# A change to a kernel

A Trainium2 kernel in raw Bass. Each change is traced through the code before it is run; then its result is given, and at the end why.

## The inputs

From the reference program:

~~~python
D_MODEL = 1024
BATCH = 1
SEQ = 512
DEPTH = 1
D_CONV = D_MODEL
CONV_WIDTH = 3
MLA_HEADS = 8
QK_NOPE = 128
QK_ROPE = 64
V_HEAD = 128
Q_LORA = 256
KV_LORA = 128
ROPE_THETA = 10000.0
Q_BLOCK = 128
MEM_LEN = 256
MEM_HEADS = 4
MEM_HEAD_DIM = D_MODEL // MEM_HEADS
N_EXPERTS = 16
EXPERT_FF = 1024
CAPACITY_FACTOR = 2
EPS = 1e-6
IN_COLS = 3 * D_CONV + Q_LORA + KV_LORA + QK_ROPE + 2 * D_MODEL
CHUNK = 64
N_META = 16
POOL_WIDTH = 512
POOL_GROUPS = 4
POOL_GROUP_DIM = POOL_WIDTH // POOL_GROUPS
POOL_WINDOWS = (2, 4, 8, 16)
GLA_HEADS = 4
GLA_DK = 64
GLA_DV = 128
GLA_KEY = GLA_HEADS * GLA_DK
GLA_VAL = GLA_HEADS * GLA_DV
GLA_GATE_RANK = 16
GLA_TAU = 16.0
D_FF = 4 * D_MODEL
IN_SIZES = (POOL_WIDTH, GLA_KEY, GLA_KEY, GLA_VAL, GLA_VAL, GLA_GATE_RANK, D_MODEL, D_MODEL)
N_IN = sum(IN_SIZES)
IN_SPLITS = [int(s) for s in np.cumsum(IN_SIZES)[:-1]]
_drawn_inputs = setup_inputs
def setup_inputs(seed=0):
    out = dict(first_inputs(seed))
    for name, value in second_inputs(seed + 1).items():
        if name != "x":
            out[name + "_2"] = value
    return out
def setup_inputs(seed=0):
    import zlib
    import numpy as np
    out = dict(_drawn_inputs(seed))
    spreads = {}
    factors = {'conv_b': 3.412,
     'q_norm_g': 8.0,
     'kv_norm_g': 8.0,
     'b_gate': 6.712,
     'norm_mem_g': 8.0,
     'norm_memkv_g': 8.0,
     'norm_moe_g': 3.392,
     'b_gate_2': 4.665,
     'gla_norm_2': 4.116}
    for name, (base, spread) in spreads.items():
        noise = np.random.default_rng([zlib.crc32(name.encode()), seed]).standard_normal(out[name].shape)
        drawn = base * np.exp(spread * noise) if base else spread * noise
        out[name] = __import__('jax').numpy.asarray(drawn.astype(out[name].dtype))
    for name, factor in factors.items():
        out[name] = (out[name] * factor).astype(out[name].dtype)
    return out
~~~

## The kernel

This version passes the check below. Parts that the changes do not touch are left out, as marked.

~~~python
from contextlib import ExitStack
import concourse.bass as bass
from concourse import mybir
import numpy as np
F32 = mybir.dt.float32
F32R = mybir.dt.float32r
I32 = mybir.dt.int32
ALU = mybir.AluOpType
ACT = mybir.ActivationFunctionType
AX_X = mybir.AxisListType.X
P = 128
D = 1024
KT = D // P
S = 512
TT = S // P
# ... lines 16 to 25 left out
EXPERTS = 16
CAP = 2 * S // EXPERTS
EPAIRS = EXPERTS // 2
# ... lines 29 to 48 left out
STREAM = [("conv", 12), ("lat", 2), ("glog", 8), ("conv_out", 4), ("mla_out", 4), ("mix_out", 4),
          ("memkv", 8), ("memq", 4), ("mem_out", 4), ("zk", 1), ("zlr", 1),
          ("zq", 1), ("zv", 2), ("za", 2), ("zr", 2), ("zga", 4), ("pool_out", 2), ("zgb", 4),
          ("gla_out", 2), ("w_out", 4), ("ffn", 8 * NFF)]
U0 = {}
_at = 0
for _name, _n in STREAM:
# ... lines 56 to 61 stand in the diff
X_BASE["ffn"] = X_BASE["mix2"] + KT
X_BASE["fin2"] = X_BASE["ffn"] + KT * NFF
NORMS = ["mix1", "mem", "moe", "fin1", "mix2", "ffn", "fin2"]
SPLIT_NORMS = ["mix1", "mem", "mix2", "ffn"]
HN_NORMS = ["mix1", "mem", "moe", "mix2", "ffn"]
Z = {}
for _name in (["k0", "k1", "k2", "k3", "lr0", "lr1", "q0", "q1", "v0", "v1", "vm0", "v2", "v3", "vm1"]
# ... lines 69 to 72 left out
class Marks:
    def __init__(self, sem):
        self.sem, self.count, self.at, self.loop, self.off = sem, 0, {}, None, 0
        self.tile, self.banks = None, {}
    def mark(self, ins, label):
        ins.then_inc(self.sem, 1)
        self.banks[label] = self.tile
        if self.loop is None:
            self.count += 1
            self.at[label] = (self.count, None)
        else:
            self.off += 1
            self.at.setdefault(label, (self.off, self.loop))
# ... lines 86 to 95 left out
def build(nc, t, out):
    with ExitStack() as ctx:
        base = 16512
        arena = ctx.enter_context(nc.sbuf_tensor("arena", [P, 53200], F32))
        def place(name, shape, dtype, offset):
            return nc.alloc_sbuf_tensor_at(name, shape, dtype, offset=offset)
        at = [base]
        def fixed(name, shape, dtype=F32):
            size = int(np.prod(shape[1:])) * 4
            h = place(name, shape, dtype, at[0])
            at[0] += (size + 31) // 32 * 32
            return h
        raw = fixed("raw", [P, RAW, 8 * UC])
        ew_at = at[0]
        w_hi01 = fixed("w_hi01", [P, 2, 8 * UC], F32R)
        w_lo01 = fixed("w_lo01", [P, 2, 8 * UC], F32R)
# ... lines 112 to 118 stand in the diff
        t_at = at[0]
        T = fixed("T", [P, 2, S])
        std_at = at[0]
# ... lines 122 to 130 left out
        gs = fixed("gs", [P, 2, 2])
        std_t = fixed("std_t", [P, TT])
        rstd_t = fixed("rstd_t", [P, TT])
        de = fixed("de", [P, 2, 8])
        R = at[0]
        assert R + 108 * 1024 <= base + 53200 * 4, (R, base + 53200 * 4)
        K = 1024
# ... lines 138 to 176 left out
        TK_hi = place("TK_hi", [P, TT, D], F32R, R + 32 * K)
        TK_lo = place("TK_lo", [P, TT, D], F32R, R + 48 * K)
        sq_fin1 = place("sq_fin1", [P, 4, S], F32, R + 32 * K)
        HF = place("HF", [P, KT, S], F32, R + 64 * K)
# ... lines 181 to 187 stand in the diff
        aff = place("aff", [P, TT, EXPERTS], F32, R + 106 * K + 768)
# ... lines 189 to 195 stand in the diff
        OT = place("OT", [P, 2, S], F32R, std_at)
        H2_hi = place("H2_hi", [P, KT, TOK], F32R, R)
        H2_lo = place("H2_lo", [P, KT, TOK], F32R, R + KT * TOK * 4)
# ... lines 199 to 203 left out
        def second(name, shape, dtype=F32):
            h = place(name, shape, dtype, b2[0])
            b2[0] += int(np.prod(shape[1:])) * 4
# ... lines 207 to 244 left out
        bank = [ctx.enter_context(nc.psum_tensor(f"bank{i}", [P, S], F32)) for i in range(8)]
        def sem(name):
            return ctx.enter_context(nc.semaphore(name))
# ... lines 248 to 266 left out
        x_ready = sem("x_ready")
# ... lines 268 to 316 left out
        router_in = sem("router_in")
        tk_hi_ready = sem("tk_hi_ready")
        tk_lo_ready = sem("tk_lo_ready")
# ... lines 320 to 326 stand in the diff
        xt_ready = sem("xt_ready")
        ot_ready = sem("ot_ready")
        gs_ready = sem("gs_ready")
# ... lines 330 to 332 left out
        xg_ready = sem("xg_ready")
# ... lines 334 to 375 left out
        marks = Marks(pe_done)
# ... lines 377 to 391 left out
            return ew_c[:, s - 10, :] if s < 14 else ew_d[:, s - 14, :]
        def gate_banks(p):
# ... lines 394 to 399 stand in the diff
            return ap.rearrange("p (k n) -> p k n", k=k)
        @block.tensor
        def _(pe):
            mark = marks.mark
            pending = [None] * NB
            n_tile = [0]
            def tile(free):
                b = n_tile[0] % NB
                n_tile[0] += 1
                if pending[b] is not None:
                    pe.wait_ge(*pending[b])
                pending[b] = free
                marks.tile = bank[b]
                return bank[b]
# ... lines 414 to 418 left out
            def mm3(o, lhs, rhs, first, last):
                pe.matmul(o, lhs[0], rhs[0], start=first, stop=False)
                pe.matmul(o, lhs[0], rhs[1], start=False, stop=False)
                return pe.matmul(o, lhs[1], rhs[0], start=False, stop=last)
            def unit(u, kt=8):
                pe.wait_ge(w_lo_ready, u + 1)
                return [dense(w_slot(u, h), kt) for h in (True, False)]
# ... lines 426 to 446 left out
            H = [H_hi, H_lo]
# ... lines 448 to 582 left out
            for h in range(MHEADS):
                if h + 1 < MHEADS:
                    mem_scores(h + 1)
                for j in range(2):
                    o = tile((mpt_1 if j else mpt_0, h + 1))
                    for i in range(TT):
                        pe.wait_ge(mp_ready, 4 * h + i + 1)
                        ins = pe.transpose(o[:, i * P:(i + 1) * P], mp[:, h % 2, i, j * P:(j + 1) * P], ident[:, :])
                    mark(ins, ("mpt", h, j))
                for i in range(2):
                    o = tile((mo_lo_ready, 2 * h + i + 1))
                    for j in range(2):
                        pe.wait_ge(mpt_1 if j else mpt_0, h + 1)
# ... lines 596 to 602 stand in the diff
                    for tt in range(TT):
# ... lines 604 to 650 stand in the diff
                    for tt in range(TT):
                        for part in (TK_hi, TK_lo):
# ... lines 653 to 670 stand in the diff
                                           SG[:, q * 256 + j:(q + 1) * 256:2], ident[:, :])
                    mark(ins, ("xg", p, half))
            def expert_step(p, w, q, lhs, acc):
# ... lines 674 to 693 left out
            def scatter(p, ms):
                for m in ms:
# ... lines 696 to 698 left out
                    if m >= 4:
                        pe.wait_ge(x_ready, 8 * p + 16 + m - 4 + 1)
                    o = bank[4 + m % 4]
                    marks.tile = o
# ... lines 703 to 706 left out
            pe.wait_ge(tk_hi_ready, 8)
            pe.wait_ge(tk_lo_ready, 8)
            pe.wait_ge(pos_ready, 1)
# ... lines 710 to 719 stand in the diff
                for q in range(4):
                    expert_step(p, 1, q, XG, up_banks(p))
                if p:
# ... lines 723 to 730 left out
                if p + 1 < EPAIRS:
# ... lines 732 to 771 left out
            for c in range(2):
                u = U0["zv"] + c
                w = unit(u)
                for j in range(2):
                    o = tile((z_copied, Z[f"v{2 * c + j}"]))
                    for i in range(2):
                        tt = 2 * j + i
# ... lines 779 to 820 left out
            for j in range(2):
                o = tile((kdt_ready, j + 1))
                for a in range(2):
                    tt = 2 * j + a
# ... lines 825 to 894 left out
        def done(eng, label, it=0):
            eng.wait_ge(pe_done, marks.value(label, it))
            return marks.banks.get(label)
        @block.scalar
        def _(act):
# ... lines 900 to 906 left out
            def squares(name, ms=range(KT)):
                n = NORMS.index(name)
                for m in ms:
                    if m >= 4:
                        act.wait_ge(acc_ready, 6 * n + m - 3)
                    if name == "mix1":
                        act.wait_ge(x_in[m // 2], 16)
                    else:
                        act.wait_ge(x_ready, X_BASE[name] + m + 1)
                    act.activation(sq_of(name)[:, (m - 1) % 3 + 1 if m else 0, :], X[:, m, :], ACT.Square).then_inc(sq_ready, 1)
# ... lines 917 to 919 left out
            def his(name, ms=range(KT), dst=H_hi):
                n = HN_NORMS.index(name)
                for m in ms:
                    act.wait_ge(hn_ready, 8 * n + m + 1)
                    act.activation(dst[:, m, :], T[:, m % 2, :], ACT.Copy).then_inc(h_hi_ready, 1)
# ... lines 925 to 935 left out
            act.activation(meta_hi[:, :, :], meta[:, :, :], ACT.Copy).then_inc(meta_hi_ready, 1)
            for i in range(4):
                u = U0["conv"] + 3 * i
                for m in (2 * i, 2 * i + 1):
# ... lines 940 to 942 left out
                    act.activation(V[:, m % 2, 1:S + 1], o[:, :], ACT.Copy).then_inc(xc_copied, 1)
                split_hi(u + 2)
                split_hi(u + 3)
                for m in (2 * i, 2 * i + 1):
                    act.wait_ge(conv_c_ready, m + 1)
                    act.activation(C_hi[:, m, :], T[:, m % 2, :], ACT.Copy).then_inc(c_hi_ready, 1)
                split_hi(u + 4)
            for m, dst in enumerate([cqn[:, 0, :], cqn[:, 1, :], ckvn[:, :], kr[:, :]]):
# ... lines 951 to 953 left out
                act.activation(dst, o[:, :], ACT.Copy).then_inc(lat_copied, 1)
# ... lines 955 to 957 left out
            for m, src in enumerate([cqn[:, 0, :], cqn[:, 1, :], ckvn[:, :]]):
                act.activation(sq[:, m, :], src, ACT.Square).then_inc(lat_sq_ready, 1)
# ... lines 960 to 976 left out
            def heads(it):
                def copy(label, dst, s):
                    o = done(act, label, it)
                    src = o if label != "qrope" else bank[5]
                    act.activation(dst, src[:, :], ACT.Copy).then_inc(s, 1)
# ... lines 982 to 1007 left out
            for i in range(4):
                for m in (2 * i, 2 * i + 1):
                    act.wait_ge(m_ready, m + 1)
                    act.activation(H_hi[:, m, :], G1[:, m, :], ACT.Copy).then_inc(m_hi_ready, 1)
# ... lines 1012 to 1016 left out
            for i in range(4):
                for k in (2 * i, 2 * i + 1):
                    act.wait_ge(mem_n_ready, k + 1)
                    act.activation(MM_hi[:, k, :], memx[:, k, :], ACT.Copy).then_inc(mem_hi_ready, 1)
                split_hi(U0["mix_out"] + i + 2)
            squares("mem")
            for i in range(8):
                for j in range(2):
# ... lines 1025 to 1030 left out
                    act.activation(dst, o[:, 0:UC], ACT.Copy).then_inc(mkv_ready, 1)
# ... lines 1032 to 1037 left out
            for i in range(4):
                for m in (2 * i, 2 * i + 1):
                    o = done(act, ("mq", m))
                    act.activation(mq[:, m, :], o[:, :], ACT.Copy).then_inc(mq_ready, 1)
                split_hi(U0["memq"] + i + 2)
            def mem_exps(h):
                for i in range(TT):
# ... lines 1045 to 1048 left out
                    o = marks.banks[("msc", h, i // 2)]
# ... lines 1050 to 1053 left out
            for h in range(MHEADS):
# ... lines 1055 to 1057 left out
                act.activation(mpt[:, 0, :], o[:, :], ACT.Copy).then_inc(mpt_0, 1)
                for i in range(2):
                    o = done(act, ("mpv", h, i))
# ... lines 1061 to 1078 stand in the diff
                    done(act, ("gather", p, half))
                    act.activation(SG[:, half * S:(half + 1) * S], bank[4 + half][:, :], ACT.Copy,
                                   scale=gs[:, p % 2, 1:2]).then_inc(xt_ready, 1)
            def featured(p):
                for half in range(2):
                    done(act, ("xg", p, half))
                    act.activation(XG[:, 4 * half:4 * half + 4, :],
                                   bank[4 + half][:, :].rearrange("p (a b) -> p a b", a=4), ACT.Copy).then_inc(xg_ready, 1)
            gathered(0)
            featured(0)
            for p in range(EPAIRS):
# ... lines 1090 to 1092 left out
                for half in range(2):
                    done(act, ("at", p, half))
                    act.activation(AT[:, 4 * half:4 * half + 4, :],
                                   up_banks(p)[half][:, :].rearrange("p (a b) -> p a b", a=4), ACT.Copy).then_inc(at_ready, 1)
# ... lines 1097 to 1102 left out
                for half in range(2):
                    act.activation(YO_hi[:, half * S:(half + 1) * S], gate_banks(p)[half][:, :], ACT.Copy,
                                   scale=gs[:, p % 2, 0:1]).then_inc(yo_hi_ready, 1)
            squares("fin1")
            root("fin1")
            act.activation(H2_hi[:, :, 0:META], meta_hi[:, :, :].bitcast(F32), ACT.Copy).then_inc(meta2_ready, 1)
            act.wait_ge(meta_lo_ready, 1)
            act.activation(H2_lo[:, :, 0:META], meta_lo[:, :, :].bitcast(F32), ACT.Copy).then_inc(meta2_ready, 1)
# ... lines 1111 to 1153 left out
            for g in range(4):
                o = done(act, ("pmix", g))
                act.activation(PH_hi[:, g, :], o[:, :], ACT.Copy, scale=vec("pool_scale_2", g)).then_inc(ph_hi_ready, 1)
# ... lines 1157 to 1168 left out
            def gates_b(i):
                for m in (2 * i, 2 * i + 1):
                    z_copy(("zgb", m), f"gb{m}", GB[:, m, :], func=ACT.Sigmoid)
                    if i >= 2:
                        h = m - 4
                        act.wait_ge(og_n_ready, h + 1)
                        act.activation(OG_hi[:, h, :], OG[:, h, :], ACT.Copy).then_inc(og_hi_ready, 1)
# ... lines 1176 to 1194 left out
            for i in range(2):
                for m in range(4 * i, 4 * i + 4):
                    act.wait_ge(y2_ready, m + 1)
                    act.activation(H_hi[:, m, :], GA[:, m, :], ACT.Copy).then_inc(y2_hi_ready, 1)
# ... lines 1199 to 1206 left out
            def hidden(it, last):
                u0 = U0["ffn"]
                for i in range(8):
                    if i < 4:
# ... lines 1211 to 1215 left out
                        for m in (2 * i, 2 * i + 1):
                            act.wait_ge(ff_ready, 8 * it + (m + 1))
                            act.activation(FF_hi[:, m, :], T[:, m % 2, :], ACT.Copy).then_inc(ff_hi_ready, 1)
                    if not (last and i + 2 >= 8):
# ... lines 1220 to 1222 left out
                        act.activation(w_slot(u, True), raw[:, u % RAW, :], ACT.Copy).then_inc(w_hi_ready, 1)
# ... lines 1224 to 1229 left out
        def _(dve):
            steps = [0]
            def link(ins):
                steps[0] += 1
                ins.then_inc(dve_step, 1)
                dve.wait_ge(dve_step, steps[0])
            def rest(dst, src, hi_part):
                return dve.tensor_tensor(out=dst, in0=src, in1=hi_part.bitcast(F32), op=ALU.subtract)
# ... lines 1238 to 1240 left out
            def accumulate(name, ms=range(1, KT - 1)):
                n = NORMS.index(name)
                for m in ms:
                    dve.wait_ge(sq_ready, 8 * n + m + 1)
                    if m > 1:
                        dve.wait_ge(acc_ready, 6 * n + m - 1)
                    s = sq_of(name)
                    dve.tensor_tensor(out=s[:, 0, :], in0=s[:, 0, :], in1=s[:, (m - 1) % 3 + 1, :],
                                      op=ALU.add).then_inc(acc_ready, 1)
# ... lines 1250 to 1286 left out
            rest(meta_lo[:, :, :], meta[:, :, :], meta_hi[:, :, :]).then_inc(meta_lo_ready, 1)
            dve.wait_ge(edges_set, 1)
            for i in range(4):
                u = U0["conv"] + 3 * i
                split_lo(u + 2)
                for m in (2 * i, 2 * i + 1):
# ... lines 1293 to 1303 left out
                    dve.scalar_tensor_tensor(out=y, in0=v[:, 2:S + 2], scalar=vec("conv_w", 16 + m), in1=y,
                                             op0=ALU.mult, op1=ALU.add).then_inc(conv_y_ready, 1)
# ... lines 1306 to 1312 left out
                for m in (2 * i, 2 * i + 1):
                    dve.wait_ge(c_hi_ready, m + 1)
                    rest(C_lo[:, m, :], T[:, m % 2, :], C_hi[:, m, :]).then_inc(c_lo_ready, 1)
# ... lines 1316 to 1333 left out
            dve.tensor_tensor(out=kr[:, :], in0=T[:, 0, :], in1=T[:, 1, :], op=ALU.add).then_inc(lat_ready, 1)
# ... lines 1335 to 1342 left out
            def heads(it):
# ... lines 1344 to 1365 left out
                def values(h):
# ... lines 1367 to 1371 left out
                    rest(C_lo[:, 2 * it + h, :], o[:, :], C_hi[:, 2 * it + h, :]).then_inc(o_lo_ready, 1)
# ... lines 1373 to 1378 left out
                dve.tensor_tensor(out=qrr[:, :], in0=T[:, 0, :], in1=T[:, 1, :], op=ALU.add).then_inc(qrr_ready, 1)
# ... lines 1380 to 1387 left out
            for i in range(4):
# ... lines 1389 to 1393 left out
                for m in (2 * i, 2 * i + 1):
                    dve.wait_ge(m_hi_ready, m + 1)
                    rest(H_lo[:, m, :], G1[:, m, :], H_hi[:, m, :]).then_inc(m_lo_ready, 1)
# ... lines 1397 to 1402 left out
            for i in range(4):
                for k in (2 * i, 2 * i + 1):
                    dve.wait_ge(mem_hi_ready, k + 1)
                    rest(MM_lo[:, k, :], memx[:, k, :], MM_hi[:, k, :]).then_inc(mem_lo_ready, 1)
                for m in (2 * i, 2 * i + 1):
                    o = done(dve, ("mix_out", m))
                    dve.tensor_tensor(out=X[:, m, :], in0=o[:, :], in1=X[:, m, :], op=ALU.add).then_inc(x_ready, 1)
                split_lo(U0["mix_out"] + i + 2)
            accumulate("mem")
            dve.wait_ge(x_ready, KT)
# ... lines 1413 to 1420 left out
            def mem_softmax(h):
                for j in range(2):
                    s = (4 * h + 2 * j) % 8
                    o = done(dve, ("msc", h, j))
                    link(dve.reduce_max(mx[:, s:s + 2], o[:, :].rearrange("p (a b) -> p a b", a=2), AX_X))
                    dve.tensor_scalar(nb[:, s:s + 2], mx[:, s:s + 2], -(MEM ** -0.5), None, ALU.mult)\
                       .then_inc(mnb_ready, 1)
                for i in range(TT):
                    s = (4 * h + i) % 8
                    dve.wait_ge(mexp_done, 4 * h + i + 1)
# ... lines 1431 to 1436 stand in the diff
                    mem_softmax(h + 1)
                o = done(dve, ("mpt", h, 1))
                dve.tensor_copy(mpt[:, 1, :], o[:, :]).then_inc(mpt_1, 1)
                for i in range(2):
                    dve.wait_ge(mo_hi_ready, 2 * h + i + 1)
                    o = marks.banks[("mpv", h, i)]
# ... lines 1443 to 1462 stand in the diff
            lg = aff[:, :, :]
            link(dve.tensor_tensor(out=lg, in0=o[:, 0:TT * EXPERTS].rearrange("p (a b) -> p a b", a=TT),
                                   in1=rstd_t[:, :].unsqueeze(2).broadcast_to([P, TT, EXPERTS]), op=ALU.mult))
# ... lines 1466 to 1494 stand in the diff
                    done(dve, ("ot", p - 1))
                dve.tensor_tensor(out=OH[:, :, :].rearrange("p t (e s) -> p t e s", e=2),
                                  in0=slot_ids[:, :].unsqueeze(1).unsqueeze(1).broadcast_to([P, TT, 2, CAP]),
                                  in1=pos[:, :, 2 * p:2 * p + 2].unsqueeze(3).broadcast_to([P, TT, 2, CAP]),
                                  op=ALU.is_equal).then_inc(oh_ready, 1)
            def routed(p):
                done(dve, ("gs", p))
                for e in range(2):
                    r = slice(e * CAP, (e + 1) * CAP)
                    dve.tensor_copy(gs[r, p % 2, 0:1], bank[6][r, e:e + 1]).then_inc(gs_ready, 1)
                dve.tensor_copy(gs[:, p % 2, 1:2], bank[6][:, 2:3]).then_inc(gs_ready, 1)
                done(dve, ("ot", p))
                dve.tensor_copy(OT[:, p % 2, :], bank[7][:, :]).then_inc(ot_ready, 1)
            def residual(p, last):
                for m in range(KT):
                    o = done(dve, ("scatter", p, m))
# ... lines 1511 to 1521 stand in the diff
                    one_hot(p + 1)
                dve.wait_ge(sg_ready, 2 * p + 2)
# ... lines 1524 to 1529 left out
                if p + 1 < EPAIRS:
# ... lines 1531 to 1538 left out
            dve.wait_ge(x_ready, X_BASE["fin1"] + KT)
# ... lines 1540 to 1546 left out
            dve.wait_ge(x_ready, X_BASE["mix2"] + KT)
# ... lines 1548 to 1553 left out
            for i in range(2):
                o = done(dve, ("z", i))
                dve.tensor_scalar(ZB[:, i, META:TOK], o[:, :], vec("b_gate_2", i), None, ALU.add).then_inc(zb_ready, 1)
# ... lines 1557 to 1660 left out
            for c in range(-1, 7):
# ... lines 1662 to 1664 left out
                for hp in range(2):
                    for e in range(2):
# ... lines 1667 to 1670 left out
                        else:
                            dve.scalar_tensor_tensor(out=ST[hp][r, c + 1, :], in0=ST[hp][r, c, :],
                                                     scalar=de[r, hp, c:c + 1], in1=u,
                                                     op0=ALU.mult, op1=ALU.add).then_inc(st_ready, 1)
            for h in range(4):
# ... lines 1676 to 1681 left out
                if h:
                    dve.wait_ge(og_hi_ready, h)
                    rest(OG_lo[:, h - 1, :], OG[:, h - 1, :], OG_hi[:, h - 1, :]).then_inc(og_lo_ready, 1)
# ... lines 1685 to 1687 left out
            rest(OG_lo[:, 3, :], OG[:, 3, :], OG_hi[:, 3, :]).then_inc(og_lo_ready, 1)
            split_lo(U0["gla_out"] + 1)
            for i in range(2):
                for m in range(4 * i, 4 * i + 4):
# ... lines 1692 to 1697 left out
                    rest(H_lo[:, m, :], GA[:, m, :], H_hi[:, m, :]).then_inc(y2_lo_ready, 1)
                split_lo(U0["gla_out"] + i + 2)
            k = SPLIT_NORMS.index("ffn")
            for i in range(4):
                for m in (2 * i, 2 * i + 1):
                    o = done(dve, ("w_out", m))
                    dve.tensor_tensor(out=X[:, m, :], in0=o[:, :], in1=X[:, m, :], op=ALU.add).then_inc(x_ready, 1)
                    if m >= 2:
                        dve.wait_ge(h_lo_ready, 8 * k + m - 1)
                    dve.wait_ge(x_ready, X_BASE["ffn"] + m + 1)
# ... lines 1708 to 1712 left out
                for m in (2 * i, 2 * i + 1):
                    dve.wait_ge(h_hi_ready, 8 * k + m + 1)
                    rest(C_lo[:, m, :], T[:, m % 2, :], C_hi[:, m, :]).then_inc(h_lo_ready, 1)
# ... lines 1716 to 1718 left out
            def hidden(it, last):
                u0 = U0["ffn"]
                for i in range(8):
                    if i < 4:
# ... lines 1723 to 1726 left out
                        for m in (2 * i, 2 * i + 1):
                            dve.wait_ge(ff_hi_ready, 8 * it + (m + 1))
                            rest(FF_lo[:, m, :], T[:, m % 2, :], FF_hi[:, m, :]).then_inc(ff_lo_ready, 1)
                    else:
                        for j in range(2):
# ... lines 1732 to 1736 left out
                            dve.tensor_tensor(out=X[:, m, :], in0=ffo[:, j, :], in1=X[:, m, :], op=ALU.add)\
                               .then_inc(x_ready, 1)
                            if last and m >= 4:
                                accumulate("fin2", (1, 2, 3) if m == 4 else (m - 1,))
                    if not (last and i + 2 >= 8):
                        u = u0 + i + 2
                        dve.wait_ge(w_hi_ready, 8 * it + (u + 1))
                        rest(w_slot(u, False), raw[:, u % RAW, :], w_slot(u, True)).then_inc(w_lo_ready, 1)
# ... lines 1745 to 1747 left out
            dve.wait_ge(x_ready, X_BASE["fin2"] + KT)
# ... lines 1749 to 1752 left out
        def _(sp):
            for dst, src in ((vecs, t["vecs"]), (meta, t["meta"])):
                sp.dma_start(full(dst), src).then_inc(consts_in, 16)
# ... lines 1756 to 1760 left out
            def load(u, src, kt=KT):
                if U0["zk"] <= u < U0["zk"] + RAW:
                    done(sp, ("mu", EPAIRS - 1, 1, 1 if u % RAW < 2 else 2))
                elif u >= RAW:
                    sp.wait_ge(w_lo_ready, u - RAW + 1)
                sp.dma_start(dense(raw[:, u % RAW, :], kt), src).then_inc(raw_in[u % RAW], 16)
# ... lines 1767 to 1770 left out
            for i in range(4):
# ... lines 1772 to 1774 left out
                if i == 0:
                    for dst, src in ((ident, t["ident"]), (rot_c, t["rot"]), (cos_t, t["cos"]), (sin_t, t["sin"])):
                        sp.dma_start(full(dst), src).then_inc(rope_in, 16)
# ... lines 1778 to 1780 left out
            sp.wait_ge(w_lo_ready, u - RAW + 1)
            slot = dense(raw[:, u % RAW, :])
            sp.dma_start(slot[:, :, 192:256], columns(w_in, c + 384, 64)).then_inc(kr_dup_in, 16)
            sp.dma_start(slot[:, :, 0:192], columns(w_in, c + 256, 192)).then_inc(raw_in[u % RAW], 16)
            matrix("glog", w_in, 8, c + 448)
            def stage(it):
                b = 2 * (NOPE + VH)
                src = t["w_uq"].rearrange("o (k p) (a h c) -> p (o k) a h c", p=P, h=2, c=QKH)
                for c0, c1, d0 in ((0, NOPE, 0), (NOPE, QKH, 2 * NOPE)):
                    for k in range(2):
                        sp.dma_start(uq_w[:, k, d0:d0 + 2 * (c1 - c0)].rearrange("p (h c) -> p h c", h=2),
                                     src[:, k, it, :, c0:c1]).then_inc(stage_in, 16)
                sp.dma_start(ukv_w[:, :], t["w_ukv"].rearrange("o p n -> p (o n)")
                             [:, it * b:(it + 1) * b]).then_inc(stage_in, 16)
            matrix("conv_out", t["w_conv_out"], 4)
            done(sp, ("glog", 15))
            stage(0)
            matrix("mla_out", t["w_mla_out"], 4)
            for it in range(1, PAIRS):
                done(sp, ("v", 1), it - 1)
                stage(it)
            done(sp, ("pv", 1), PAIRS - 1)
# ... lines 1803 to 1808 stand in the diff
            matrix("mem_out", t["w_mem_out"], 4)
            experts = [t[n].rearrange("o e (q p j) f -> (o e) q p (j f)", q=4, p=P, j=2)
                       for n in ("w_exp_gate", "w_exp_up", "w_exp_down")]
            for g in range(EPAIRS * EUNITS):
                p, w, q, e = g // EUNITS, g % EUNITS // 8, g % 8 // 2, g % 2
                if g >= ESLOTS:
                    b = g - ESLOTS
                    done(sp, ("mu", b // EUNITS, b % EUNITS // 8, b % 8 // 2))
                elif g < 2:
                    done(sp, ("mla_out", KT - 1))
                elif g < 2 + RAW:
                    sp.wait_ge(w_lo_ready, U0["zk"])
# ... lines 1821 to 1827 stand in the diff
            matrix("zk", z, 1, zcol["zk"])
            matrix("zlr", z, 1, zcol["zlr"])
            done(sp, ("scatter", EPAIRS - 1, KT - 1))
            sp.wait_ge(x_ready, X_BASE["fin1"] + KT)
            for dst, src in ((reset, t["reset"]), (gate_up, t["w_gate_up_2"].rearrange("o k n -> (o k) n")),
                             (pmix, t["w_pool_mix_2"].rearrange("o g c e -> c (o g) e"))):
                sp.dma_start(full(dst), src).then_inc(b2_in, 16)
            done(sp, ("ss", NORMS.index("mix2"), KT - 1))
            sp.dma_start(full(lmask), t["lmask"]).then_inc(lmask_in, 16)
# ... lines 1837 to 1848 left out
            def hidden_loads(it):
# ... lines 1850 to 1852 left out
                for i in range(8):
                    c = (i % 4) * UC
                    sp.wait_ge(w_lo_ready, 8 * it + (u0 + i - RAW + 1))
# ... lines 1856 to 1860 left out
            for m in range(KT):
                sp.wait_ge(out_ready, m + 1)
                sp.dma_start(out_v[:, m, :], X[:, m, :]).then_inc(stored, 16)
            sp.wait_ge(stored, 16 * KT)
def constants():
    c = {"ident": np.eye(P, dtype=np.float32)}
    c["slot_ids"] = np.tile(np.arange(1, CAP + 1, dtype=np.float32), (P, 1))
    half = ROPE // 2
    rot = np.zeros((P, P), np.float32)
    for b in range(0, P, ROPE):
        for i in range(half):
# ... lines 1872 to 1877 stand in the diff
    reset = np.ones(TOK, np.float32)
    reset[0] = 0.0
    reset[META::CHUNK] = 0.0
    c["reset"] = np.tile(reset, (P, 1))
    i = np.arange(P)
    m = np.zeros((P, LEVELS + 1, P), np.float32)
# ... lines 1884 to 1887 left out
    m[:, LEVELS, :] = np.eye(P, dtype=np.float32)
# ... lines 1889 to 1917 left out
~~~

## The check

Each version is built for the chip and then run in the instruction-level simulator with its race detector on. The run must end, and the outputs must be finite and agree with the reference within bounds. A version can fail by a data race, a semaphore race, a deadlock, NaN or inf, wrong values, a read of memory that it has not written, or a refusal by the build. The simulator fills memory that was never written with NaN and refuses most reads of bytes that still belong to an earlier tile. The race detector takes semaphore waits and drains, with what follows from them, as order. Queue order serves between TensorE's matmuls and transposes, except in the row-tile case below; on another engine it does not order a compute instruction's write after an earlier compute instruction's read, whatever the distance. It also counts as data races, when nothing orders them, two engines on one PSUM bank and 32-partition quadrant, reads included; two matmuls from different row tiles of one tiling mode into one bank and quadrant; and two Pool instructions in which different Q7 cores both read or both write the same 16 partitions, the cores being counted from each operand's start partition. A wait on an engine's compute instruction covers its earlier compute instructions. Most reads of SBUF or PSUM bytes last written under another tensor's name are refused, padding included.

## Change 1, to the kernel above

~~~diff
--- before.py
+++ after.py
@@ -56,6 +56,7 @@
     U0[_name] = _at
     _at += _n
 EUNITS = 24
+BUSY = 44
 ESLOTS = 16
 X_BASE = {"mem": 0, "moe": KT, "fin1": KT + KT * EPAIRS}
 X_BASE["mix2"] = X_BASE["fin1"] + KT
@@ -112,7 +113,9 @@
         X = fixed("X", [P, KT, S])
         ident = fixed("ident", [P, P])
         ones = fixed("ones", [P, P])
+        rot_at = at[0]
         rot_c = fixed("rot_c", [P, P])
+        tri = place("tri", [P, P], F32, rot_at)
         vecs = fixed("vecs", [P, NVEC + 2])
         sq_at = at[0]
         sq = fixed("sq", [P, 4, S])
@@ -181,7 +184,7 @@
         XG = place("XG", [P, KT, P], F32, R + 96 * K)
         AT = place("AT", [P, KT, P], F32, R + 100 * K)
         aff_t = place("aff_t", [EXPERTS, S], F32, R + 100 * K)
-        mask = place("mask", [EXPERTS, S], F32, R + 102 * K)
+        picked = place("picked", [P, TT, EXPERTS], F32, R + 102 * K)
         OH = place("OH", [P, TT, P], F32R, R + 104 * K)
         w_router = place("w_router", [P, KT, EXPERTS], F32, R + 106 * K)
         slot_ids = place("slot_ids", [P, CAP], F32, R + 106 * K + 512)
@@ -189,7 +192,6 @@
         pos = place("pos", [P, TT, EXPERTS + 2], F32, R + 107 * K)
         m8 = place("m8", [EXPERTS, 8], F32, R + 107 * K + 288)
         affr = place("affr", [P, TT, EPAIRS, 3], F32, R + 107 * K + 320)
-        lin1 = place("lin1", [EXPERTS, S], F32, t_at)
         SG = place("SG", [P, D], F32, t_at)
         YO_hi = place("YO_hi", [P, D], F32R, sq_at)
         YO_lo = place("YO_lo", [P, D], F32R, sq_at + 4 * K)
@@ -320,7 +322,8 @@
         logit_ready = sem("logit_ready")
         logit_exp = sem("logit_exp")
         aff_ready = sem("aff_ready")
-        pos_t_ready = sem("pos_t_ready")
+        left_ready = sem("left_ready")
+        picked_ready = sem("picked_ready")
         pos_ready = sem("pos_ready")
         oh_ready = sem("oh_ready")
         affr_ready = sem("affr_ready")
@@ -394,6 +397,13 @@
             return bank[0:2] if p % 2 == 0 else bank[2:4]
         def up_banks(p):
             return bank[2:4] if p % 2 == 0 else bank[0:2]
+        def tk_part(h, n):
+            if n < 4:
+                return h[:, n, 0:S]
+            tt, c = 2 * (n % 2), S + 256 * (n // 2 - 2)
+            return h[:, tt:tt + 2, c:c + 256]
+        def tk_view(o, n):
+            return o[:, :] if n < 4 else o[:, :].rearrange("p (a b) -> p a b", a=2)
         def sq_of(name):
             return sq_fin1 if name == "fin1" else sq
         def dense(ap, k=8):
@@ -596,7 +606,7 @@
                         c = h * MEM + i * P
                         ins = pe.matmul(o[:, :], mv[:, j, c:c + P], mpt[:, j, :], start=(j == 0), stop=(j == 1))
                     mark(ins, ("mpv", h, i))
-            pe.wait_ge(router_in, 32)
+            pe.wait_ge(router_in, 48)
             def logits(ks):
                 for k in ks:
                     pe.wait_ge(hn_ready, 16 + k + 1)
@@ -604,47 +614,81 @@
                         ins = pe.matmul(bank[5][:, tt * EXPERTS:(tt + 1) * EXPERTS], HF[:, k, tt * P:(tt + 1) * P],
                                         w_router[:, k, :], start=(k == 0 and tt == 0), stop=(k == KT - 1 and tt == TT - 1))
                 return ins
-            def token_major(dh):
+            def token_major(k0, n, at):
+                per = 4 // n
+                for j in range(TT // per):
+                    o = tile((tk_lo_ready, at + j + 1))
+                    for i in range(4):
+                        tt = per * j + i // n
+                        ins = pe.transpose(o[:, i * P:(i + 1) * P], HF[:, k0 + i % n, tt * P:(tt + 1) * P], ident[:, :])
+                    mark(ins, ("tk", at + j))
+            n = NORMS.index("moe")
+            def token_sums(j):
                 for tt in range(TT):
-                    o = tile((tk_lo_ready, TT * dh + tt + 1))
-                    for i in range(4):
-                        ins = pe.transpose(o[:, i * P:(i + 1) * P], HF[:, 4 * dh + i, tt * P:(tt + 1) * P], ident[:, :])
-                    mark(ins, ("tk", tt, dh))
-            for i in range(4):
+                    ins = pe.matmul(bank[4][:, tt:tt + 1], sq[:, j, tt * P:(tt + 1) * P], ones[:, 0:1],
+                                    start=(j == 0 and tt == 0), stop=(j == 1 and tt == TT - 1))
+                return ins
+            for i in range(3):
                 dense_tiles(U0["mem_out"] + i, "mem_out", 2 * i, S, H, lambda m: (x_ready, 8 + m + 1),
                             ready=(mo_lo_ready, 0))
                 if i:
                     logits((2 * i - 2, 2 * i - 1))
-                if i == 3:
-                    token_major(0)
-            marks.tile = bank[5]
-            mark(logits((6, 7)), "logits")
-            n = NORMS.index("moe")
+            token_major(0, 4, 0)
+            w = unit(U0["mem_out"] + 3)
+            for i in range(2):
+                o = tile((x_ready, 8 + 6 + i + 1))
+                for k in range(KT):
+                    ins = mm3(o[:, :], [x[:, k, i * P:(i + 1) * P] for x in w], [x[:, k, :] for x in H], k == 0, k == KT - 1)
+                mark(ins, ("mem_out", 6 + i))
+                if i == 0:
+                    logits((4, 5))
+                    token_major(4, 2, 4)
+            marks.at[("unit", U0["mem_out"] + 3)] = marks.at[("mem_out", 7)]
+            logits((6,))
             pe.wait_ge(std_ready, n)
             pe.wait_ge(acc_ready, 6 * n + 6)
+            token_sums(0)
+            marks.tile = bank[5]
+            mark(logits((7,)), "logits")
             pe.wait_ge(sq_ready, 8 * n + KT)
-            for tt in range(TT):
-                for j in range(2):
-                    ins = pe.matmul(bank[4][:, tt:tt + 1], sq[:, j, tt * P:(tt + 1) * P], ones[:, 0:1],
-                                    start=(j == 0), stop=(j == 1))
-            mark(ins, ("ss", n, KT - 1))
-            marks.banks[("ss", n, KT - 1)] = bank[4]
-            token_major(1)
+            marks.tile = bank[4]
+            mark(token_sums(1), ("ss", n, KT - 1))
+            token_major(6, 2, 6)
             pe.wait_ge(aff_ready, 1)
             marks.tile = bank[6]
             for tt in range(TT):
                 ins = pe.transpose(bank[6][0:EXPERTS, tt * P:(tt + 1) * P], aff[:, tt, :], ident[:, :])
             mark(ins, "aff_t")
-            pe.wait_ge(pos_t_ready, 2)
+            pe.wait_ge(tk_hi_ready, 4)
+            for i in range(BUSY):
+                pe.matmul(bank[5][:, :], TK_hi[:, i % TT, 0:P], TK_hi[:, i % TT, 0:S], start=True, stop=True)
+            pe.wait_ge(left_ready, 1)
             marks.tile = bank[7]
             for tt in range(TT):
                 ins = pe.transpose(bank[7][:, tt * EXPERTS:(tt + 1) * EXPERTS], aff_t[:, tt * P:(tt + 1) * P],
                                    ident[0:EXPERTS, 0:EXPERTS])
+            mark(ins, "left")
+            pe.wait_ge(picked_ready, 1)
+            marks.tile = bank[6]
+            pe.matmul(bank[6][:, 0:TT * EXPERTS], tri[:, :], picked[:, :, :].rearrange("p a b -> p (a b)"),
+                      start=True, stop=False)
+            for s in range(1, TT):
+                ins = pe.matmul(bank[6][:, s * EXPERTS:TT * EXPERTS], ones[:, :],
+                                picked[:, 0:TT - s, :].rearrange("p a b -> p (a b)"), start=False, stop=(s == TT - 1))
             mark(ins, "pos")
             flush()
+            def scales(p):
+                pe.wait_ge(affr_ready, 1)
+                if p >= 2:
+                    pe.wait_ge(x_ready, 8 * (p - 2) + 16 + KT)
+                for tt in range(TT):
+                    ins = pe.matmul(bank[6][:, 0:3], OH[:, tt, :].bitcast(F32), affr[:, tt, p, :],
+                                    start=(tt == 0), stop=(tt == TT - 1))
+                mark(ins, ("gs", p))
             def route(p):
                 pe.wait_ge(oh_ready, p + 1)
-                pe.wait_ge(affr_ready, 1)
+                if p == 0:
+                    scales(p)
                 for half in range(2):
                     if p >= 2:
                         pe.wait_ge(x_ready, 8 * (p - 2) + 16 + 4 + half + 1)
@@ -653,18 +697,14 @@
                             ins = pe.matmul(bank[4 + half][:, :], OH[:, tt, :], part[:, tt, half * S:(half + 1) * S],
                                             start=(tt == 0 and part is TK_hi), stop=(tt == TT - 1 and part is TK_lo))
                     mark(ins, ("gather", p, half))
-                if p >= 2:
-                    pe.wait_ge(x_ready, 8 * (p - 2) + 16 + KT)
-                for tt in range(TT):
-                    ins = pe.matmul(bank[6][:, 0:3], OH[:, tt, :].bitcast(F32), affr[:, tt, p, :],
-                                    start=(tt == 0), stop=(tt == TT - 1))
-                mark(ins, ("gs", p))
+                if p:
+                    scales(p)
                 for tt in range(TT):
                     ins = pe.transpose(bank[7][:, tt * P:(tt + 1) * P], OH[:, tt, :].bitcast(F32), ident[:, :])
                 mark(ins, ("ot", p))
             def feature_turn(p):
-                pe.wait_ge(xt_ready, 2 * p + 2)
                 for half in range(2):
+                    pe.wait_ge(xt_ready, 2 * p + half + 1)
                     for i in range(4):
                         q, j = 2 * half + i // 2, i % 2
                         ins = pe.transpose(bank[4 + half][:, i * P:(i + 1) * P],
@@ -710,10 +750,10 @@
             route(0)
             feature_turn(0)
             for p in range(EPAIRS):
-                pe.wait_ge(xg_ready, 2 * p + 2)
                 if p:
                     pe.wait_ge(at_ready, 2 * p)
                 for q in range(4):
+                    pe.wait_ge(xg_ready, 2 * p + q // 2 + 1)
                     expert_step(p, 0, q, XG, gate_banks(p))
                 if p:
                     pe.wait_ge(yo_lo_ready, 2 * p)
@@ -1061,18 +1101,20 @@
                     act.activation(H_hi[:, 2 * h + i, :], o[:, :], ACT.Copy).then_inc(mo_hi_ready, 1)
             for i in range(2):
                 split_hi(U0["mem_out"] + i + 2)
-            def token_major(dh, tts=range(TT)):
-                for tt in tts:
-                    o = done(act, ("tk", tt, dh))
-                    act.activation(TK_hi[:, tt, dh * S:(dh + 1) * S], o[:, :], ACT.Copy).then_inc(tk_hi_ready, 1)
-            squares("moe")
-            token_major(0)
+            def token_major(ns):
+                for n in ns:
+                    o = done(act, ("tk", n))
+                    act.activation(tk_part(TK_hi, n), tk_view(o, n), ACT.Copy).then_inc(tk_hi_ready, 1)
+            squares("moe", range(6))
+            token_major(range(4))
+            squares("moe", (6,))
+            token_major((4, 5))
+            squares("moe", (7,))
             done(act, ("ss", NORMS.index("moe"), KT - 1))
             act.activation(std_t[:, :], bank[4][:, 0:TT], ACT.Sqrt, bias=eps, scale=1.0 / D).then_inc(std_ready, 1)
-            token_major(1, (0, 1))
             act.wait_ge(logit_ready, 1)
             act.activation(aff[:, :, :], aff[:, :, :], ACT.Exp).then_inc(logit_exp, 1)
-            token_major(1, (2, 3))
+            token_major((6, 7))
             def gathered(p):
                 act.wait_ge(gs_ready, 3 * p + 3)
                 for half in range(2):
@@ -1431,6 +1473,11 @@
                     link(dve.reciprocal(ri[:, s:s + 1], sm[:, s:s + 1]))
                     dve.tensor_scalar(mp[:, h % 2, i, :], mp[:, h % 2, i, :], ri[:, s:s + 1], None,
                                       ALU.mult).then_inc(mp_ready, 1)
+            def token_lo(ns):
+                for n in ns:
+                    dve.wait_ge(tk_hi_ready, n + 1)
+                    o = marks.banks[("tk", n)]
+                    rest(tk_part(TK_lo, n), tk_view(o, n), tk_part(TK_hi, n)).then_inc(tk_lo_ready, 1)
             mem_softmax(0)
             for h in range(MHEADS):
                 if h + 1 < MHEADS:
@@ -1443,20 +1490,19 @@
                     rest(H_lo[:, 2 * h + i, :], o[:, :], H_hi[:, 2 * h + i, :]).then_inc(mo_lo_ready, 1)
             for i in range(4):
                 for m in (2 * i, 2 * i + 1):
+                    if m == 7:
+                        token_lo((0, 1, 2, 3))
+                        accumulate("moe", (6,))
+                        token_lo((4, 5))
                     o = done(dve, ("mem_out", m))
                     dve.tensor_tensor(out=X[:, m, :], in0=o[:, :], in1=X[:, m, :], op=ALU.add).then_inc(x_ready, 1)
                     dve.wait_ge(x_ready, KT + m + 1)
                     dve.tensor_scalar(HF[:, m, :], X[:, m, :], vec("norm_moe_g", m), None, ALU.mult).then_inc(hn_ready, 1)
-                    if m >= 2:
+                    if 2 <= m < 7:
                         accumulate("moe", (m - 1,))
                 if i < 2:
                     split_lo(U0["mem_out"] + i + 2)
-            def token_lo(dh, tts=range(TT)):
-                for tt in tts:
-                    dve.wait_ge(tk_hi_ready, TT * dh + tt + 1)
-                    o = marks.banks[("tk", tt, dh)]
-                    rest(TK_lo[:, tt, dh * S:(dh + 1) * S], o[:, :], TK_hi[:, tt, dh * S:(dh + 1) * S]).then_inc(tk_lo_ready, 1)
-            token_lo(0)
+            link(dve.memset(pos[:, :, :], 0.0))
             dve.wait_ge(std_ready, NORMS.index("moe") + 1)
             link(dve.reciprocal(rstd_t[:, :], std_t[:, :]))
             o = done(dve, "logits")
@@ -1466,29 +1512,34 @@
             link(dve.reduce_max(mx[:, 0:TT], lg, AX_X))
             dve.tensor_tensor(out=aff[:, :, :], in0=lg, in1=mx[:, 0:TT].unsqueeze(2).broadcast_to([P, TT, EXPERTS]),
                               op=ALU.subtract).then_inc(logit_ready, 1)
-            token_lo(1, (0, 1))
             dve.wait_ge(logit_exp, 1)
             link(dve.reduce_sum(sm[:, 0:TT], aff[:, :, :], AX_X))
             link(dve.reciprocal(ri[:, 0:TT], sm[:, 0:TT]))
             dve.tensor_tensor(out=aff[:, :, :], in0=aff[:, :, :],
                               in1=ri[:, 0:TT].unsqueeze(2).broadcast_to([P, TT, EXPERTS]), op=ALU.mult)\
                .then_inc(aff_ready, 1)
-            dve.memset(lin1[:, :], 1.0)
-            token_lo(1, (2,))
-            link(dve.memset(pos[:, :, :], 0.0))
-            o = done(dve, "aff_t")
-            dve.tensor_copy(aff_t[:, :], o[0:EXPERTS, :]).then_inc(pos_t_ready, 1)
-            dve.wait_ge(pos_t_ready, 1)
-            for _ in range(CAP // 8):
-                link(dve.max(out=m8[:, :], in_=aff_t[:, :]))
-                link(dve.match_replace(out=aff_t[:, :], in_to_replace=m8[:, :], in_values=aff_t[:, :], imm_value=-1.0))
-            link(dve.tensor_scalar(mask[:, :], aff_t[:, :], 0.0, None, ALU.is_lt))
-            link(dve.tensor_tensor_scan(aff_t[:, :], lin1[:, :], mask[:, :], 0.0, ALU.mult, ALU.add))
-            dve.tensor_tensor(out=aff_t[:, :], in0=aff_t[:, :], in1=mask[:, :], op=ALU.mult).then_inc(pos_t_ready, 1)
-            token_lo(1, (3,))
+            dve.wait_ge(router_in, 48)
+            dve.wait_ge(aff_ready, 1)
+            link(dve.tensor_copy(affr[:, :, :, 0:2], aff[:, :, :].rearrange("p t (a b) -> p t a b", b=2)))
+            dve.tensor_copy(affr[:, :, :, 2:3], rstd_t[:, :].unsqueeze(2).unsqueeze(3).broadcast_to([P, TT, EPAIRS, 1]))\
+               .then_inc(affr_ready, 1)
+            token_lo((6,))
+            left = done(dve, "aff_t")[0:EXPERTS, :]
+            for i in range(CAP // 8):
+                link(dve.max(out=m8[:, :], in_=left))
+                ins = dve.match_replace(out=aff_t[:, :], in_to_replace=m8[:, :], in_values=left, imm_value=-1.0)
+                left = aff_t[:, :]
+                if i + 1 < CAP // 8:
+                    link(ins)
+            ins.then_inc(left_ready, 1)
+            token_lo((7,))
+            o = done(dve, "left")
+            dve.tensor_scalar(picked[:, :, :], o[:, 0:TT * EXPERTS].rearrange("p (a b) -> p a b", a=TT), 0.0, None,
+                              ALU.is_lt).then_inc(picked_ready, 1)
+            dve.wait_ge(picked_ready, 1)
             o = done(dve, "pos")
-            dve.tensor_copy(pos[:, :, 0:EXPERTS], o[:, 0:TT * EXPERTS].rearrange("p (a b) -> p a b", a=TT))\
-               .then_inc(pos_ready, 1)
+            dve.tensor_tensor(out=pos[:, :, 0:EXPERTS], in0=o[:, 0:TT * EXPERTS].rearrange("p (a b) -> p a b", a=TT),
+                              in1=picked[:, :, :], op=ALU.mult).then_inc(pos_ready, 1)
             dve.wait_ge(pos_ready, 1)
             def one_hot(p):
                 if p:
@@ -1511,11 +1562,7 @@
                     dve.tensor_tensor(out=X[:, m, :], in0=o[:, :], in1=X[:, m, :], op=ALU.add).then_inc(x_ready, 1)
                     if last and m >= 2:
                         accumulate("fin1", (m - 1,))
-            dve.wait_ge(router_in, 32)
             one_hot(0)
-            link(dve.tensor_copy(affr[:, :, :, 0:2], aff[:, :, :].rearrange("p t (a b) -> p t a b", b=2)))
-            dve.tensor_copy(affr[:, :, :, 2:3], rstd_t[:, :].unsqueeze(2).unsqueeze(3).broadcast_to([P, TT, EPAIRS, 1]))\
-               .then_inc(affr_ready, 1)
             routed(0)
             for p in range(EPAIRS):
                 if p + 1 < EPAIRS:
@@ -1803,6 +1850,7 @@
             sp.dma_start(memx[:, :, :], t["memT"].rearrange("(k p) s -> p k s", p=P)).then_inc(mem_in, 16)
             sp.dma_start(w_router[:, :, :], t["w_router"]).then_inc(router_in, 16)
             sp.dma_start(slot_ids[:, :], t["slot_ids"]).then_inc(router_in, 16)
+            sp.dma_start(tri[:, :], t["tri"]).then_inc(router_in, 16)
             matrix("mix_out", t["w_mix_out"], 4)
             matrix("memkv", t["w_mem_kv"], 8)
             matrix("memq", t["w_mem_q"], 4)
@@ -1821,7 +1869,7 @@
                 elif g < 14:
                     done(sp, ("mem_out", KT - 1))
                 else:
-                    done(sp, ("tk", TT - 1, 1))
+                    done(sp, ("tk", 7))
                 sp.dma_start(expert_slot(g), experts[w][2 * p + e, q]).then_inc(ew_in[g % ESLOTS], 16)
             z = t["w_in_2"]
             zcol = {"zk": 768, "zlr": 2048, "zq": 512, "zv": 1024, "za": 0, "zr": 1536}
@@ -1872,6 +1920,7 @@
             rot[b + half + i, b + i] = -1.0
             rot[b + i, b + half + i] = 1.0
     c["rot"] = rot
+    c["tri"] = np.triu(np.ones((P, P), np.float32))
     inv = (1.0 / (np.float32(10000.0) ** (np.arange(0, ROPE, 2, dtype=np.float32) / np.float32(ROPE)))).astype(np.float32)
     ang = np.arange(S, dtype=np.float32)[None, :] * np.tile(inv, P // half)[:, None]
     c["cos"], c["sin"] = np.cos(ang).astype(np.float32), np.sin(ang).astype(np.float32)
~~~

### Trace

1. Hunks, in order.
- `BUSY = 44`: a count of filler matmuls.
- `tri` is placed at `rot_at`, on the bytes of `rot_c`.
- `mask` becomes `picked` [128,4,16] at R+102K; `lin1` goes.
- `pos_t_ready` becomes `left_ready` and `picked_ready`.
- `tk_part` and `tk_view` are new: for n<4 a token tile of 512 features, for n=4..7 two token tiles by 256 features.
- TensorE: `router_in` to 48; `token_major(k0, n, at)`; `token_sums` in bank 4; mem_out tiles 6 and 7 written out by hand; logits in bank 5; aff_t in bank 6; filler in bank 5; "left" in bank 7; "pos" in bank 6; `scales` in bank 6.
- Feature turn and expert loop: finer waits on `xt_ready` and `xg_ready`.
- ScalarE: squares and `token_major` interleaved.
- VectorE: `token_lo` moved into the m == 7 pass; routing rewritten; affr moved up.
- SP: `tri` load, and `done(sp, ("tk", 7))`. Constants: `tri`.

2. `tri` over `rot_c`: can the load overwrite rotation data still in use? The load follows `done(sp, ("pv", 1), PAIRS - 1)` on the SP queue. The rotation is MLA work, and a wait on a TensorE mark covers the earlier TensorE instructions. Every rotation matmul that comes before that mark is therefore finished. The rotation lines themselves are left out. TensorE reads `tri` under its own name after `pe.wait_ge(router_in, 48)`, which is three DMAs of 16, so all have landed.

3. `tk_part` shapes. n=4: tt=0, c=512+256*0, giving [128,2,256]. n=5: tt=2, c=512. n=6: tt=0, c=768. n=7: tt=2, c=768. On TensorE, `token_major(4, 2, 4)` has per=2; j=0 handles tt=0,0,1,1 and k=4,5,4,5, which matches the view with a=2. Features 512 to 767 are k=4,5. The layout agrees.

4. Next, the TensorE order around mem_out, with the PSUM ring. The ring is `b = n_tile[0] % NB`, then `pe.wait_ge(*pending[b])`. NB is defined in a left-out line. Can the printed code bound it?
- The removed code kept logits accumulating in `bank[5]` while `dense_tiles` took tiles for m=2..7 and four token tiles followed. A ring of 6 to 8 banks would hand out bank 5 in those ten tiles and destroy the sums. Hence NB is at most 5.
- With NB=5, bank 4 belongs to the ring. The removed code wrote the sums of squares to `bank[4]` right after mem_out 7 and tk tiles 0..3, which are the last five tiles. If bank 4 held one of the four tk tiles, the sums would overwrite it before ScalarE copied it, since ScalarE did `squares("moe")` first and TensorE had waited for those squares but not for the copies. If bank 4 held mem_out 7, the next tile, the first of `token_major(1)`, would be bank 4 again. Its pending wait, `x_ready` for m=7, is already met, so nothing would hold it back from overwriting the sums before the Sqrt.
- The earlier version passes, so NB is at most 4. Four also fits the explicit uses of banks 4 to 7.

5. Running the new TensorE sequence with NB=4, calling the bank of mem_out 0 bank r:
- i=0..2: mem_out 0..5 take r, r+1, r+2, r+3, r, r+1, each freed by `(x_ready, 8 + m + 1)`.
- `token_major(0, 4, 0)`: per=1, j=0..3. tk 0 takes r+2, with pending `(tk_lo_ready, 1)`; tk 1 takes r+3, pending 2; tk 2 takes r, pending 3; tk 3 takes r+1, pending 4. Their own waits are on x_ready for m=2..5, which VectorE gives.
- `w = unit(...)`, then `o = tile((x_ready, 8 + 6 + i + 1))` with i=0: the next bank is r+2, that of tk 0. TensorE executes `wait_ge(tk_lo_ready, 1)` before the first matmul of mem_out 6.

6. Who raises `tk_lo_ready` to 1? Only `rest(tk_part(TK_lo, n), ...).then_inc(tk_lo_ready, 1)` inside `token_lo`. Its first call is in the mem_out loop on VectorE:
`if m == 7:` then `token_lo((0, 1, 2, 3))`. The earlier passes are m=0..6. In pass m=6 VectorE runs `o = done(dve, ("mem_out", m))`, a wait on `pe_done` for the mark of mem_out 6. That mark comes from `mark(ins, ("mem_out", 6 + i))` at i=0, after the matmuls of step 5.

7. Is there an escape from this cycle? TensorE waits for VectorE's `token_lo` of n=0. VectorE waits, one pass earlier, for TensorE's mem_out 6. Both queues run in program order, and ScalarE increments neither `tk_lo_ready` nor `pe_done`. ScalarE reaches tk 0 after `squares("moe", range(6))`, which needs only X 0..5, and raises `tk_hi_ready` to 4; VectorE never gets to read that. The semaphore starts at zero, since the removed tile waits also counted from 1. With NB=3, mem_out 6 would wait for `tk_lo_ready` 2, with the same result. The cycle stands for every ring size that step 4 leaves, on every schedule.

8. Tile mem_out 7, had the ring moved on: tk 4 waits for tk_lo 2, tk 5 for 3, mem_out 7 for 4. VectorE does `token_lo` 0..3 before its wait on mem_out 7, so these would be served. The missing bank lies only in the pass m=6.

9. The remaining places, briefly. `token_sums` starts only at j=0, tt=0. The Trainium skill's page on PSUM states that `first_mm` clears the bits of the whole bank in the written quadrants, so the columns tt=1..3 overwrite and j=1 adds. `sq[:, 1, :]` holds m=7, as (7-1)%3+1=1, and is read after `sq_ready` 8n+8.

10. Accumulations for "moe": m=2..6 give 1..5 and the m == 7 pass gives 6, so `acc_ready` 6n+6 is complete.

11. Ranks: `tri` is upper triangular, so as stationary operand it gives an inclusive prefix within a token tile. Each s=1..3 adds the totals of tile 0..3-s to columns s*16..63. Multiplying by `picked` zeroes the rest, as before. VectorE takes bank 6 as its only PSUM input, and `picked` is SBUF.

12. Top-k: the first `max` and `match_replace` read bank 6, partitions 0..15, and `match_replace` writes `aff_t` in full. All but the last replacement are linked, and `left_ready` guards the last for TensorE. The bank 6 reads are finished before "pos" overwrites the bank.

13. Filler: it writes bank 5 after `aff_ready`, which follows VectorE's read of the logits there. TK_hi for tk 0..3 is covered by `tk_hi_ready` 4, and columns 0..511 are those tiles.

14. Weighing. Ranks, layout, sums and filler hold. The one fault is the cycle: TensorE's tile for mem_out 6 reuses the bank of tk 0 and needs `tk_lo_ready` 1, while VectorE must see mem_out 6 before `token_lo`. It is certain, and met before any routing code runs. The forecast is a deadlock.

Verdict before the run: it deadlocks (chance of passing: 4 in 100).

### Result

The version deadlocked.

~~~text
DeadlockException: Deadlock detected!
simulate(): machine quiescent with 45 timeline(s) still parked — deadlock:
  core 0 I-10037: parked on SemWait { wait: SyncWait { sync_type: semaphore, id: 131, ant_name: Some("pe_done"), wait_mode: sem_ge_imm, wait_value: Some(238), wait_reg: None }, receive_overhead_ns: 7 }
  core 0 I-11352: parked on SemWait { wait: SyncWait { sync_type: semaphore, id: 131, ant_name: Some("pe_done"), wait_mode: sem_ge_imm, wait_value: Some(241), wait_reg: None }, receive_overhead_ns: 0 }
  core 0 I-11883: parked on SemWait { wait: SyncWait { sync_type: semaphore, id: 96, ant_name: Some("barrier_Pool_Activation_PE_DVE_SP_gather"), wait_mode: sem_ge_imm, wait_value: Some(4), wait_reg: None }, receive_overhead_ns: 8 }
  core 0 I-3250: parked on SemWait { wait: SyncWait { sync_type: semaphore, id: 192, ant_name: Some("tk_lo_ready"), wait_mode: sem_ge_imm, wait_value: Some(1), wait_reg: None }, receive_overhead_ns: 29 }
[cut]
~~~

## Trying a fix

Steps 5 to 7 found this. pe_done 238, four after tk 0, is likely VectorE's wait for mem_out 6; 241 is likely SP's for mem_out 7; tk_lo_ready 1 is TensorE's in tile(). Pass m == 6 must serve tk 0 to 3 first.

~~~diff
--- before.py
+++ after.py
@@ -1491,6 +1491,7 @@
             for i in range(4):
                 for m in (2 * i, 2 * i + 1):
+                    if m == 6:
+                        token_lo((0, 1, 2, 3))
                     if m == 7:
-                        token_lo((0, 1, 2, 3))
                         accumulate("moe", (6,))
                         token_lo((4, 5))
~~~

Before pass m == 6, x_ready and acc_ready already admit squares 0 to 5, so ScalarE can raise tk_hi_ready to 4 and VectorE tk_lo_ready to 4 without mem_out 6. Tiles mem_out 6, tk 4, tk 5 and mem_out 7 are then all served, and counts stay the same. The main risk is that TK_hi and TK_lo, now written before mem_out 6 and 7, share bytes with something placed in the left-out lines, or that routing hides a second fault. Chance of passing: 82 in 100.

The patched version passed the check.

The run confirms that the cycle is gone and, for the simulator, that no second fault or byte clash shows; it was not run on a chip. The patch cures the fault. With four banks mem_out 6 needs only tk 0, so the add of mem_out 6 now also waits for ScalarE's copies of tk 1 to 3, which the cycle itself did not ask for. The naming of 238 and 241 stays an inference. It is not the only place to mend: with four banks, serving only tk 0 in pass m == 6 and the rest in pass m == 7 would also break the cycle (not run).

## Why change 1 failed

The rule comes from the code: in-order queues whose waits form a circle never move. Before the change TensorE took the token tiles after mem_out 7, and VectorE ran `token_lo(0)` after its whole mem_out loop, so no mem_out tile waited for `tk_lo_ready`. The waits are real semaphore waits, and the Trainium skill's page on debugging hangs lists unsatisfiable waits as a cause, so a chip would hang too (not run).

The trace in hindsight. The forecast was right. Steps 5 and 6 decided it.

Step 4 is false where it says "m=2..7 and four token tiles" and "those ten tiles". Logits start after the tiles of m=2 and 3, so m=4..7 plus four token tiles make eight. Eight still covers every bank of a ring of up to eight, so its bound stands.

NB rests on a left-out line, and a parked value of 1 fits both three and four banks. Step 7 says that squares 0 to 5 need only X 0..5; squares 4 and 5 also wait for `acc_ready`, which passes m=2 and 3 give, so the cycle is unaffected. Step 7 is also wrong about NB=3: TensorE would stop earlier, at the tile of tk 3, on `tk_lo_ready` 1, and would not reach mem_out 6 or a wait for 2; the cycle is the same. Step 2 also leaned on left-out rotation lines. The patched version passes with the routing, sums, filler and `tri` unchanged, which settles the doubts of steps 2, 3 and 8 to 13 for the simulator.

To carry over. When tiles from a shared PSUM ring are inserted ahead of an existing tile, check, for each tile that reuses a bank, that the engine releasing the bank does so before it waits for the result of that tile or of any later work in the same queue.
